# A change to a kernel

A Trainium2 kernel in raw Bass. Each change is traced through the code before it is run; then its result is given, and at the end why.

## The inputs

From the reference program:

~~~python
D_MODEL = 1024
BATCH = 1
SEQ = 512
DEPTH = 1
D_A = D_MODEL
K_A = 3
D_B = D_MODEL
K_B = 31
N_MEM = 256
N_HEADS = 4
HEAD_DIM = D_MODEL // N_HEADS
D_ATT = N_HEADS * HEAD_DIM
N_BRANCH = 3
D_FF = 2816
K_F = 3
EPS = 1e-6
IN_SPLITS = (3 * D_A, 3 * D_A + 2 * D_B, 3 * D_A + 2 * D_B + D_ATT)
D_IN = 3 * D_A + 2 * D_B + D_ATT + N_BRANCH * D_MODEL
N_MIXERS = 4
NEG = -1e30
BIG = 1e30
T5_BUCKETS = 32
T5_MAX_DIST = 128
ATTN_HEADS = 16
HEAD_DIM_2 = D_MODEL // ATTN_HEADS
KV_HEADS = 4
GQA = ATTN_HEADS // KV_HEADS
Q_BLOCK = 128
SWA_WINDOW = 128
RWKV_HEAD = 64
RWKV_HEADS = D_MODEL // RWKV_HEAD
RWKV_LORA_W = 64
RWKV_LORA_A = 64
RWKV_GN_EPS = 64e-5
NSA_CMP_LEN = 32
NSA_CMP_STRIDE = 16
NSA_CMP_HIDDEN = 128
NSA_SEL_LEN = 64
NSA_TOPK = 16
NSA_WINDOW = 512
NSA_SEL_QCHUNK = 64
LRU_WIDTH = 1280
LRU_BLOCKS = 16
LRU_BLOCK = LRU_WIDTH // LRU_BLOCKS
LRU_C = 8.0
CONV_WIDTH = 4
_drawn_inputs = setup_inputs
def setup_inputs(seed=0):
    out = dict(first_inputs(seed))
    for name, value in second_inputs(seed + 1).items():
        if name != "x":
            out[name + "_2"] = value
    return out
def setup_inputs(seed=0):
    import zlib
    import numpy as np
    out = dict(_drawn_inputs(seed))
    spreads = {}
    factors = {'norm_mix_g': 2.859,
     'norm_mem_g': 8.0,
     'b_gate': 8.0,
     'conv_b_bias': 4.177,
     'ln_b_g': 7.733,
     'ln_b_b': 8.0,
     'norm_ffn_g': 4.333,
     'norm_final_g': 2.913,
     'norm_g_2': 5.023,
     'a_sinks_2': 33.825}
    for name, (base, spread) in spreads.items():
        noise = np.random.default_rng([zlib.crc32(name.encode()), seed]).standard_normal(out[name].shape)
        drawn = base * np.exp(spread * noise) if base else spread * noise
        out[name] = __import__('jax').numpy.asarray(drawn.astype(out[name].dtype))
    for name, factor in factors.items():
        out[name] = (out[name] * factor).astype(out[name].dtype)
    return out
~~~

## The kernel

This version passes the check below. Parts that the changes do not touch are left out, as marked.

~~~python
from contextlib import ExitStack
import concourse.bass as bass
from concourse import mybir
F32 = mybir.dt.float32
F32R = mybir.dt.float32r
ALU = mybir.AluOpType
ACT = mybir.ActivationFunctionType
AX_X = mybir.AxisListType.X
P = 128
SEQ = 512
D = 1024
KT = D // P
MEM = 256
TAPS = 31
F_TILES = 22
HEADS_A, HEADS_B, KV_B = 4, 16, 4
# ... lines 17 to 20 left out
SLOTS = 4
R_KV = 0
R_LONG = 4
R_Q = 8
R_SHORT = 10
# ... lines 26 to 31 left out
R_QKV = 47
R_Z = 50
R_LAST = 52
ROUNDS = 54
DOWN_SKIPS = 4
# ... lines 37 to 41 left out
LN_MEAN = 4
LN_CENTRE = {5: (0, 1), 6: (2, 3), 7: (4, 5), 8: (6, 7)}
# ... lines 44 to 49 stand in the diff
                  ("gate_b", 3 * KT), ("short_w", 3 * KT), ("g_ffn", KT), ("ffn_w", 3 * 2 * F_TILES),
                  ("g_final", KT), ("g_second", KT), ("g_last", KT), ("sinks", HEADS_B)):
# ... lines 52 to 55 left out
def build(nc, weights, x, mem, params, consts, table, onehot, out):
    with ExitStack() as ctx:
        base = 16512
        top = [0]
        def sb(name, shape, dt, kb=None):
            n = 4
            for v in shape[1:]:
                n *= v
            if kb is None:
                at = TEMPS + top[0]
                top[0] += (n + 31) // 32 * 32
            else:
                at = int(kb * 1024)
            return nc.alloc_sbuf_tensor_at(name, shape, dt, offset=base + at)
        TEMPS = 185 * 1024
        def sem(name):
            return ctx.enter_context(nc.semaphore(name))
# ... lines 73 to 77 left out
        long_u = sb("long_u", [P, KT, SEQ + 1], F32, 80)
# ... lines 79 to 102 left out
        q2 = sb("q2", [P, KT, SEQ], F32, 129)
        k2 = sb("k2", [P, 2, SEQ], F32, 145)
        v2 = sb("v2", [P, 4, 2 * P], F32, 149)
        z = sb("z", [P, KT, SEQ], F32, 153)
        o2 = sb("o2", [P, KT, SEQ], F32, 48)
        o2_high = sb("o2_high", [P, KT, SEQ], F32R, 97)
        o2_low = sb("o2_low", [P, KT, SEQ], F32R, 113)
        x3 = sb("x3", [P, KT, SEQ], F32, 129)
        result = sb("result", [P, KT, SEQ], F32, 153)
        probs = sb("probs", [P, 4, 2 * P], F32, 177)
        probs_t = sb("probs_t", [P, 2, SEQ], F32, 181)
        sw_probs = [probs, sb("sw_probs1", [P, 4, 2 * P], F32, 169)]
        sw_probs_t = [probs_t, sb("sw_probs_t1", [P, 2, SEQ], F32, 173)]
        par = sb("par", [P, N_PARAMS], F32)
# ... lines 117 to 124 stand in the diff
        stat_col = sb("stat_col", [P, 8], F32)
        root_col = sb("root_col", [P, 8], F32)
        small = sb("small", [P, 6, 4], F32)
        sw_small = [small, sb("sw_small1", [P, 6, 4], F32), sb("sw_small2", [P, 6, 4], F32)]
        sw_probs.append(gate.rearrange("p a (b c) -> p (a b) c", b=2))
        gain2 = sb("gain2", [P, KT], F32)
        assert TEMPS + top[0] + base <= 229344, TEMPS + top[0] + base - 229344
        short_c = gate[:, 0, :]
        short_t = gate[:, 1, :]
# ... lines 134 to 140 stand in the diff
        neg_sb = sb("neg_sb", [HEADS_B, 3 * P], F32, 70)
        ones, ident = ones_sb[:, :], ident_sb[:, :]
        def col(name, j):
            return par[:, bass.ds(j + PARAMS[name], 1)]
        acc = ctx.enter_context(nc.psum_tensor("acc", [P, SLOTS, SEQ], F32))
        side = ctx.enter_context(nc.psum_tensor("side", [P, 4, SEQ], F32))
# ... lines 147 to 151 left out
        unit_done = sem("unit_done")
        taken = [sem(f"result_taken{s}") for s in range(SLOTS)]
# ... lines 154 to 157 left out
        pads_set = sem("pads_set")
# ... lines 159 to 168 left out
        act_low = sem("act_low")
        conv_step = sem("conv_step")
# ... lines 171 to 177 left out
        mean_done = sem("mean_done")
        mean_read = sem("mean_read")
# ... lines 180 to 207 left out
        gained_cleared = sem("gained_cleared")
# ... lines 209 to 222 left out
        sw_turned = sem("sw_turned")
        sw_turned_act = sem("sw_turned_act")
# ... lines 225 to 237 stand in the diff
        def older(step):
            return sum(1 for t in range(step) if t % 8 >= 2)
# ... lines 240 to 248 stand in the diff
            for i in range(2):
                sp.dma_start(mem_in[:, 4 * i:4 * i + 4, :], mem[:, 4 * i:4 * i + 4, :]).then_inc(mem_landed[i], 16)
# ... lines 251 to 260 left out
                sp.dma_start(out[:, j, :], result[:, j, :]).then_inc(stored, 16)
            sp.wait_ge(stored, 16 * KT)
# ... lines 263 to 269 stand in the diff
            pool.dma_start(table_sb[:, :], table).then_inc(tables_landed, 16)
            pool.dma_start(onehot_sb[:, :], onehot[0:32, :]).then_inc(tables_landed, 16)
# ... lines 272 to 282 left out
        def _(act):
            def round_high(m, s):
# ... lines 285 to 288 left out
                act.activation(w_high[:, s, :], raw[s][:, :], ACT.Copy).then_inc(weight_high, 1)
            def ahead(m, s):
                round_high(m + (s + 2) // 4, (s + 2) % 4)
# ... lines 292 to 321 left out
            for m in range(R_KV, R_LONG):
                for s in range(SLOTS):
# ... lines 324 to 330 left out
                    elif s % 2 == 1:
                        act.wait_ge(unit_done, 4 * m + s + 1)
                        at = 4 * P * (m - 2) + 2 * P * (s // 2)
                        for t in range(2):
                            act.activation(v_mem[:, t, at:at + 2 * P], acc[:, s - 1 + t, 0:2 * P], ACT.Copy)\
                               .then_inc(taken[s - 1 + t], 1)
# ... lines 337 to 345 left out
            with act.Fori(R_Q, R_SHORT) as m:
                for s in range(SLOTS):
                    ahead(m, s)
                    act.wait_ge(unit_done, 4 * m + (s + 1))
                    act.activation(q[:, 4 * m + (s - 4 * R_Q), :], acc[:, s, :], ACT.Copy,
                                   scale=1.0 / 16).then_inc(taken[s], 1)
            def attend(head, stage):
                if stage == 1:
                    act.wait_ge(scores_done, head + 1)
                    act.wait_ge(row_max, head + 1)
                    for t in range(4):
# ... lines 357 to 367 stand in the diff
                           .then_inc(o_high_done, 1)
            def short_body(i):
                for e in range(12):
                    m, s, tile, what = 3 * i + (R_SHORT + e // 4), e % 4, 4 * i + e // 3, e % 3
                    ahead(m, s)
                    attend(2 * i + e // 6, e % 6)
                    if what == 0:
                        act.wait_ge(unit_done, 4 * m + (s + 1))
                        at_least(act, short_step, 4 * tile - 3)
                        if tile == 0:
                            act.wait_ge(taken[1], R_SHORT)
                        act.activation(short_c, acc[:, s, :], ACT.Copy).then_inc(taken[s], 1)
                    if what == 2:
                        act.wait_ge(short_step, 4 * tile + 4)
                        act.activation(ya_high[:, tile, :], part[:, e // 3 % 2, :], ACT.Copy)\
# ... lines 383 to 388 stand in the diff
                    if s % 2 == 1:
                        gate_of(m, s // 2, col("gate_b", 2 * m + (s // 2 - 2 * first + KT * branch)))
                    if extra:
                        extra(m, s)
            def merge_high(m, s):
                if s % 2 == 1:
                    j = 2 * m + (s // 2 - 2 * R_MIX_B)
                    act.wait_ge(merge_done, j + (KT + 1))
                    act.activation(m_high[:, j, :], merged[:, j, :], ACT.Copy).then_inc(merged_high, 1)
            with act.Fori(R_MIX_A, R_MIX_C) as m:
                mix_round(m, R_MIX_A, 0)
            def ln_work(m, s):
# ... lines 401 to 406 left out
                for k in LN_TILES.get(i, ()):
                    act.wait_ge(ln_scaled, k + 1)
                    act.activation(part[:, k % 2, :], part[:, k % 2, :], ACT.Silu, bias=col("ln_b", k),
                                   scale=col("ln_g", k)).then_inc(ln_silu, 1)
                    act.wait_ge(ln_silu, k + 1)
                    act.activation(yb_high[:, k, :], part[:, k % 2, :], ACT.Copy).then_inc(ln_high, 1)
            for m in range(R_MIX_C, R_MIX_B):
                mix_round(m, R_MIX_C, 2, ln_work)
            with act.Fori(R_MIX_B, R_OUT) as m:
                mix_round(m, R_MIX_B, 1, merge_high)
            def residual_round(m, first, norm, src):
# ... lines 418 to 424 stand in the diff
                residual_round(m, R_OUT, N_FFN, x1)
            root(N_FFN)
            high_tiles(2 * KT, h_high, SEQ)
            def up_round(m):
                for s in range(SLOTS):
                    ahead(m, s)
# ... lines 431 to 433 left out
                    act.wait_ge(unit_done, 4 * m + (s + 1))
                    at_least(act, ffn_mul, 2 * m + (half - 2 * R_UP - 1))
                    act.activation(ffn_y[s], acc[:, s, :], ACT.Copy, scale=col("ffn_w", w)).then_inc(ffn_first, 1)
                    if s % 2 == 1:
                        act.wait_ge(taken[s - 1], m + 1)
                        act.activation(ffn_y[s - 1], ffn_y[s - 1], ACT.Silu).then_inc(ffn_silu, 1)
                        act.wait_ge(ffn_mul, j + 1)
                        act.activation(f_high[:, j, :], part[:, half, :], ACT.Copy).then_inc(ffn_high, 1)
# ... lines 442 to 444 left out
            def down_body(i):
                for e in range(12):
                    m, s, n = 3 * i + (R_DOWN + e // 4), e % 4, 4 * i + e // 3
                    ahead(m, s)
                    if e % 3 == 2:
                        act.wait_ge(taken[e // 3], i + (R_DOWN + 1))
# ... lines 451 to 458 left out
            act.activation(root_col[:, 4:8], stat_col[:, 4:8], ACT.Sqrt, scale=float(D)).then_inc(root2_done, 1)
            root(N_FINAL)
            high_tiles(3 * KT, xn_high, SEQ)
            for m in range(R_QKV, R_QKV + 2):
                for s in range(SLOTS):
                    ahead(m, s)
                    act.wait_ge(unit_done, 4 * m + s + 1)
                    act.activation(q2[:, 4 * (m - R_QKV) + s, :], acc[:, s, :], ACT.Copy, scale=1.0 / 8)\
                       .then_inc(taken[s], 1)
            m = R_QKV + 2
            for s in range(SLOTS):
# ... lines 470 to 472 left out
                act.wait_ge(unit_done, 4 * m + s + 1)
                if s < 2:
                    act.activation(k2[:, s, :], acc[:, s, :], ACT.Copy).then_inc(taken[s], 1)
                else:
                    for t in range(2):
# ... lines 478 to 488 stand in the diff
                act.wait_ge(sw_minus, step + 1)
                act.wait_ge(sw_step, 6 * step + 6)
                for r in range(4):
# ... lines 492 to 512 stand in the diff
            for m in range(R_LAST, ROUNDS):
                residual_round(m, R_LAST, N_LAST, x3)
            root(N_LAST)
        @block.tensor
        def _(pe):
            def product(m, s, moving, width=SEQ, blocks=range(KT), bank=None, first=True, last=True,
                        used=None, ready=None):
# ... lines 520 to 526 stand in the diff
                    for w, v in ((w_high, 0), (w_high, 1), (w_low, 0)):
                        mm = pe.matmul(acc[:, bank, 0:width], w[:, s, b * P:(b + 1) * P], moving[v][:, k, :],
                                       start=first and b == 0 and w is w_high and v == 0,
                                       stop=last and b == len(blocks) - 1 and w is w_low)
                mm.then_inc(unit_done, 1)
# ... lines 532 to 538 stand in the diff
                        for w, v in ((w_high, 0), (w_high, 1), (w_low, 0)):
                            mm = pe.matmul(acc[:, s + i, 0:width], w[:, s + i, k * P:(k + 1) * P],
                                           moving[v][:, k, :], start=k == 0 and w is w_high and v == 0,
                                           stop=k == KT - 1 and w is w_low)
                        if k == KT - 1:
                            mm.then_inc(unit_done, 1)
# ... lines 545 to 551 stand in the diff
                    for k in range(KT):
                        for v, w in ((0, w_high), (0, w_low), (1, w_high)):
                            mm = pe.matmul(acc[:, s + t // half, at:at + 2 * P], still[v][:, k, t * P:(t + 1) * P],
                                           w[:, s:s + 2, k * P:(k + 1) * P], start=k == 0 and v == 0 and w is w_high,
                                           stop=k == KT - 1 and v == 1)
                mm.then_inc(unit_done, 2)
            def total(norm, width):
                pe.wait_ge(square_added, KT * (norm + 1))
                for t in range(width // P):
                    mm = pe.matmul(side[:, 3, t:t + 1], sum_sq[:, t * P:(t + 1) * P], ones[:, 0:1],
                                   start=True, stop=True)
                mm.then_inc(stat_done, 1)
            def spread(norm, width):
                pe.wait_ge(root_done, norm + 1)
                for t in range(width // P):
                    mm = pe.matmul(side[:, 3, t * P:(t + 1) * P], root_col[:, t:t + 1].broadcast_to((P, P)), ident,
                                   start=True, stop=True)
                mm.then_inc(rstd_ready, 1)
# ... lines 570 to 575 left out
            for s in range(2, SLOTS):
                product(0, s, memory, MEM)
            total(N_X, SEQ)
            for s in range(SLOTS):
                product(1, s, memory, MEM)
                if s == 1:
                    spread(N_X, SEQ)
# ... lines 583 to 590 stand in the diff
                if stage == 0:
                    for s in range(SLOTS):
                        pe.wait_ge(taken[s], R_SHORT)
                    at_least(pe, o_low_done, 2 * head)
                    for t in range(4):
                        for d in range(2):
                            mm = pe.matmul(side[:, t // 2, MEM * (t % 2):MEM * (t % 2) + MEM],
# ... lines 598 to 604 stand in the diff
                    for t in range(4):
                        for b in range(2):
# ... lines 607 to 613 stand in the diff
                        for b in range(2):
                            mm = pe.matmul(side[:, d, :], v_mem[:, b, (2 * head + d) * P:(2 * head + d + 1) * P],
                                           probs_t[:, b, :], start=b == 0, stop=b == 1)
                    mm.then_inc(pv_done, 1)
# ... lines 618 to 626 left out
            with pe.Fori(R_MIX_A, R_MIX_C) as m:
                mix_round(m, (ya_high, ya_low))
            pe.wait_ge(o_low_done, KT)
            for m in range(R_MIX_C, R_MIX_B):
                for s in range(SLOTS):
                    product(m, s, h if s % 2 == 0 else (o_high, o_low))
# ... lines 633 to 639 stand in the diff
                        spread(N_LN, SEQ)
            product(R_MIX_B, 0, h)
            product(R_MIX_B, 1, (yb_high, yb_low), ready=(ln_low, 0))
            product(R_MIX_B, 2, h)
            product(R_MIX_B, 3, (yb_high, yb_low))
            with pe.Fori(R_MIX_B + 1, R_OUT) as m:
# ... lines 646 to 659 left out
            def down_body(i):
                for e in range(12):
                    m, s = 3 * i + (R_DOWN + e // 4), e % 4
                    blocks = (range(0, 8), range(8, 15), range(15, 22))[e % 3]
# ... lines 664 to 674 left out
            for t in range(SEQ // P):
                mm = pe.matmul(side[:, 2, t:t + 1], sum_gained[:, t * P:(t + 1) * P], ones[:, 0:1],
                               start=True, stop=True)
            mm.then_inc(gained_stat, 1)
            pe.wait_ge(root2_done, 1)
            for t in range(SEQ // P):
                mm = pe.matmul(side[:, 2, t * P:(t + 1) * P], root_col[:, 4 + t:5 + t].broadcast_to((P, P)), ident,
                               start=True, stop=True)
            mm.then_inc(rstd2_ready, 1)
            xn = (xn_high, xn_low)
            two(R_QKV, 0, xn, (act_low, 3 * KT))
            spread(N_FINAL, SEQ)
            for s in range(2, SLOTS):
                product(R_QKV, s, xn)
            for s in range(SLOTS):
                product(R_QKV + 1, s, xn)
# ... lines 691 to 699 stand in the diff
            def scores(step):
                g, p, at, n, blocks = window_of(step)
                at_least(pe, sw_step, 6 * (step - 2) + 4)
                for r in range(4):
                    mm = pe.matmul(side[:, 2 * (step % 2) + r // 2, MEM * (r % 2) + P * blocks[0]:MEM * (r % 2) + MEM],
                                   q2[at:at + 64, 4 * p + r, n * P:(n + 1) * P],
                                   k2[at:at + 64, p, (n - 1 + blocks[0]) * P:(n + 1) * P], start=True, stop=True)
                mm.then_inc(sw_scores, 1)
            def turn(step):
                blocks = window_of(step)[4]
                pe.wait_ge(sw_ready, step + 1)
                at_least(pe, sw_turned_act, step)
                at_least(pe, sw_turned_dve, older(step))
                for b in blocks:
                    for r in range(4):
# ... lines 715 to 740 stand in the diff
                product(R_LAST, s, (o2_high, o2_low))
            for s in range(SLOTS):
                product(R_LAST + 1, s, (o2_high, o2_low))
# ... lines 744 to 746 left out
        def _(dve):
# ... lines 748 to 753 left out
            def ahead(m, s):
                take_low(m + (s + 2) // 4, (s + 2) % 4)
# ... lines 756 to 772 left out
            def scale_tile(first, k, src, gain, width):
                dve.scalar_tensor_tensor(part[:, k % 2, 0:width], src, col(gain, k), side[:, 3, 0:width],
                                         ALU.mult, ALU.mult).then_inc(scaled, 1)
            def low_tile(first, k, high, low, width):
                dve.wait_ge(act_high, first + k + 1)
                dve.tensor_tensor(low[:, k, :], part[:, k % 2, 0:width], high[:, k, :].bitcast(F32), ALU.subtract)\
                   .then_inc(act_low, 1)
            def scale_all(norm, first, src, gain, high, low, width):
                dve.wait_ge(rstd_ready, norm + 1)
                for k in range(KT):
                    at_least(dve, act_low, first + k - 1)
                    scale_tile(first, k, src[:, k, :], gain, width)
                    if k:
                        low_tile(first, k - 1, high, low, width)
                low_tile(first, KT - 1, high, low, width)
            taps = list(range(1, TAPS)) + [0]
            def conv(tile, ops):
# ... lines 790 to 803 stand in the diff
                        dve.scalar_tensor_tensor(conv_acc[:, shift:SEQ], long_u[:, tile, 1:SEQ + 1 - shift], w,
                                                 conv_acc[:, shift:SEQ], ALU.mult, ALU.add).then_inc(conv_step, 1)
# ... lines 806 to 812 stand in the diff
            dve.wait_ge(par_landed, 48)
            mean_square(N_MEM, MEM)
# ... lines 815 to 817 left out
            for m in range(R_KV, R_LONG):
# ... lines 819 to 830 left out
            with dve.Fori(R_LONG, R_Q) as m:
                for s in range(SLOTS):
                    ahead(m, s)
                    if s % 2 == 1:
                        half = s // 2
                        dve.wait_ge(taken[s - 1], m + 1)
                        dve.wait_ge(unit_done, 4 * m + (s + 1))
                        dve.tensor_tensor(long_u[:, 2 * m + (half - 2 * R_LONG), 1:SEQ + 1], acc[:, s, :],
                                          gate[:, half, :], ALU.mult).then_inc(taken[s], 1)
            dve.wait_ge(pads_set, 2)
            for s in (1, 3):
                dve.wait_ge(taken[s], R_Q)
# ... lines 843 to 851 left out
            def attend(head, stage):
                if stage == 1:
                    dve.wait_ge(scores_done, head + 1)
                    dve.tensor_reduce(small[:, 0, :], side[:, 0:2, :].rearrange("p a (b c) -> p (a b) c", b=2),
                                      AX_X, ALU.max, negate=True).then_inc(row_max, 1)
                if stage == 2:
                    dve.wait_ge(exp_done, 4 * head + 4)
                    dve.reciprocal(small[:, 2, :], small[:, 1, :]).then_inc(recip_rows, 1)
                    dve.wait_ge(recip_rows, head + 1)
# ... lines 861 to 871 stand in the diff
                        dve.tensor_tensor(o_low[:, 2 * head + d, :], side[:, d, :],
                                          o_high[:, 2 * head + d, :].bitcast(F32), ALU.subtract)\
                           .then_inc(o_low_done, 1)
            def short_body(i):
                for e in range(12):
# ... lines 877 to 881 left out
                    if what == 1:
                        dve.wait_ge(taken[(s - 1) % 4], m + (1 if s else 0))
                        dve.wait_ge(unit_done, 4 * m + (s + 1))
                        at_least(dve, short_step, n)
                        dve.tensor_tensor(short_t, acc[:, s, :], short_c, ALU.mult).then_inc(short_step, 1)
# ... lines 887 to 889 left out
                        for shift in (1, 2):
# ... lines 891 to 894 left out
                            ins.then_inc(short_step if shift == 1 else taken[s], 1)
                    if what == 2:
                        dve.wait_ge(unit_done, 4 * m + (s + 1))
                        dve.wait_ge(taken[(s - 1) % 4], m + (1 if s else 0))
                        at_least(dve, short_low, tile - 1)
                        dve.tensor_tensor(part[:, t % 2, :], acc[:, s, :], short_y, ALU.mult).then_inc(short_step, 1)
                        dve.wait_ge(short_step, n + 4)
                        dve.memset(small[:, 5, 0:1], 0.0).then_inc(taken[s], 1)
                        dve.wait_ge(short_high, tile + 1)
                        dve.tensor_tensor(ya_low[:, tile, :], part[:, t % 2, :], ya_high[:, tile, :].bitcast(F32),
                                          ALU.subtract).then_inc(short_low, 1)
# ... lines 906 to 911 stand in the diff
                    if s % 2 == 1:
                        half = s // 2
                        j = 2 * m + (half - 2 * first)
                        dve.wait_ge(taken[s - 1], m + 1)
                        dve.wait_ge(unit_done, 4 * m + (s + 1))
                        if kind == 0:
                            dve.tensor_tensor(merged[:, j, :], acc[:, s, :], gate[:, half, :], ALU.mult)\
                               .then_inc(taken[s], 1)
                        else:
# ... lines 921 to 926 left out
                            dve.memset(small[:, 5, 0:1], 0.0).then_inc(taken[s], 1)
# ... lines 928 to 933 left out
            def ln_work(m, s):
                i = 4 * (m - R_MIX_C) + s
                if i <= CONV_ENDS:
                    rest = steps * KT - 8 * CONV_Q - CONV_SHORT - 16 * CONV_A
# ... lines 938 to 948 stand in the diff
                if i == LN_ROOT:
# ... lines 950 to 982 left out
            def up_round(m):
                for s in range(SLOTS):
# ... lines 985 to 990 left out
                    dve.scalar_tensor_tensor(y[:, 1:SEQ], acc[:, s, 0:SEQ - 1], col("ffn_w", w + 1), y[:, 1:SEQ],
                                             ALU.mult, ALU.add).then_inc(ffn_step, 1)
                    dve.wait_ge(ffn_step, 4 * m + (s + 1 - 4 * R_UP))
                    dve.scalar_tensor_tensor(y[:, 2:SEQ], acc[:, s, 0:SEQ - 2], col("ffn_w", w), y[:, 2:SEQ],
                                             ALU.mult, ALU.add).then_inc(taken[s], 1)
                    if s % 2 == 1:
                        dve.wait_ge(taken[s], m + 1)
                        dve.wait_ge(ffn_silu, j + 1)
                        at_least(dve, ffn_low, j - 1)
                        dve.tensor_tensor(part[:, half, :], ffn_y[s - 1], y, ALU.mult).then_inc(ffn_mul, 1)
# ... lines 1001 to 1006 left out
            def down_body(i):
                for e in range(12):
                    m, s, n = 3 * i + (R_DOWN + e // 4), e % 4, 4 * i + e // 3
                    ahead(m, s)
                    if e % 3 == 2:
                        dve.wait_ge(unit_done, 4 * m + (s + 1))
                        dve.tensor_tensor(x2[:, n, :], acc[:, e // 3, :], x1[:, n, :], ALU.add)\
                           .then_inc(taken[e // 3], 1)
# ... lines 1015 to 1024 stand in the diff
            dve.tensor_tensor(gain2[:, :], g_final, g_second, ALU.mult).then_inc(gain2_done, 1)
            down_body(0)
            dve.wait_ge(strip_done, 1)
            dve.tensor_tensor(strip[:, :], side[0:HEADS_B, 2, 0:3 * P], neg_sb[:, :], ALU.add).then_inc(strip_ready, 1)
# ... lines 1029 to 1034 left out
            dve.scalar_tensor_tensor(stat_col[:, 4:8], stat_col[:, 0:4], EPS * D, side[:, 2, 0:4],
                                     ALU.mult, ALU.add).then_inc(second_step, 1)
# ... lines 1037 to 1042 left out
            for k in range(KT):
                at_least(dve, act_low, 3 * KT + k - 1)
                dve.scalar_tensor_tensor(part[:, k % 2, :], x2[:, k, :], gain2[:, k:k + 1], side[:, 2, :],
                                         ALU.mult, ALU.mult).then_inc(scaled, 1)
# ... lines 1047 to 1053 stand in the diff
                    if k == 0:
                        continue
                    if k == 1:
                        dve.wait_ge(rstd_ready, N_FINAL + 1)
                    if k <= KT:
                        k -= 1
                        dve.scalar_tensor_tensor(y_res[:, k, :], x2[:, k, :], col("g_final", k), side[:, 3, :],
                                                 ALU.mult, ALU.mult).then_inc(y_ready, 1)
            dve.wait_ge(bias_landed, 16)
            def biased(step):
# ... lines 1064 to 1068 left out
                for r in range(4):
                    at = MEM * (r % 2)
# ... lines 1071 to 1077 left out
                dve.tensor_scalar(sm[:, 0, :], sm[:, 5, :], -1.0, None, ALU.mult).then_inc(sw_minus, 1)
                dve.tensor_tensor(sm[:, 2, :], sink, sm[:, 5, :], ALU.subtract).then_inc(sw_step, 1)
            def normalised(step):
# ... lines 1081 to 1083 left out
                dve.tensor_tensor(sm[:, 4, :], sm[:, 1, :], sm[:, 2, :], ALU.add).then_inc(sw_sum, 1)
                dve.wait_ge(sw_sum, step + 1)
                dve.reciprocal(sm[:, 4, :], sm[:, 4, :]).then_inc(sw_recip, 1)
                dve.wait_ge(sw_recip, step + 1)
                dve.tensor_tensor(pr[:, :, lo:], pr[:, :, lo:],
# ... lines 1089 to 1094 stand in the diff
            def gated_low_of(k):
                dve.wait_ge(gated_high, k + 1)
                dve.tensor_tensor(o2_low[:, k, :], part[:, k % 2, :], o2_high[:, k, :].bitcast(F32), ALU.subtract)\
                   .then_inc(gated_low, 1)
            biased(0)
# ... lines 1100 to 1112 stand in the diff
                    gated_low_of(GATE_EARLY[step - 1])
                if step in GATE_EARLY:
                    gate_tile(GATE_EARLY[step])
# ... lines 1116 to 1126 left out
            for k in range(KT):
                dve.scalar_tensor_tensor(result[:, k, :], x3[:, k, :], col("g_last", k), side[:, 3, :],
                                         ALU.mult, ALU.mult).then_inc(result_ready, 1)
# ... lines 1130 to 1201 left out
~~~

## The check

Each version is built for the chip and then run in the instruction-level simulator with its race detector on. The run must end, and the outputs must be finite and agree with the reference within bounds. A version can fail by a data race, a semaphore race, a deadlock, NaN or inf, wrong values, a read of memory that it has not written, or a refusal by the build. The simulator fills memory that was never written with NaN and refuses most reads of bytes that still belong to an earlier tile.

## Change 1, to the kernel above

~~~diff
--- before.py
+++ after.py
@@ -44,6 +44,7 @@
 LN_TOTAL = 9
 LN_ROOT = 10
 LN_TILES = {11: (0, 1), 12: (2, 3), 13: (4, 5), 14: (6, 7)}
+Z_BANK = 3
 PARAMS = {}
 _at = 0
 for _name, _n in (("g_mix", KT), ("g_mem", KT), ("long_w", KT * TAPS), ("long_b", KT), ("ln_g", KT), ("ln_b", KT),
@@ -117,8 +118,9 @@
         ones_sb = sb("ones_sb", [P, P], F32)
         ident_sb = sb("ident_sb", [P, P], F32, 96.25)
         gate = sb("gate", [P, 2, SEQ], F32)
-        conv_acc = sb("conv_acc", [P, SEQ], F32)
-        conv_sum = sb("conv_sum", [P, SEQ], F32)
+        convs = sb("convs", [P, 2, SEQ], F32)
+        conv_acc, conv_sum = convs[:, 0, :], convs[:, 1, :]
+        sw_probs_t.append(convs)
         part = sb("part", [P, 2, SEQ], F32)
         square = sb("square", [P, 2, SEQ], F32)
         sum_sq = sb("sum_sq", [P, SEQ], F32)
@@ -134,7 +136,7 @@
         short_y = square[:, 0, :]
         mean = conv_sum
         sum_gained = conv_sum
-        ffn_y = [gate[:, 0, :], gate[:, 1, :], conv_acc[:, :], conv_sum[:, :]]
+        ffn_y = [gate[:, 0, :], gate[:, 1, :], conv_acc, conv_sum]
         strip = sb("strip", [HEADS_B, 3 * P], F32, 64)
         table_sb = sb("table_sb", [32, HEADS_B], F32, 66)
         onehot_sb = sb("onehot_sb", [32, 3 * P], F32, 68)
@@ -225,13 +227,18 @@
         sw_turned_dve = sem("sw_turned_dve")
         sw_pv = sem("sw_pv")
         sw_out = sem("sw_out")
+        z_silu = sem("z_silu")
         gated = sem("gated")
         gated_high = sem("gated_high")
         gated_low = sem("gated_low")
         result_ready = sem("result_ready")
         stored = sem("stored")
-        def uses(m):
-            return m - DOWN_SKIPS if isinstance(m, int) and m >= R_QKV else m
+        def uses(m, s):
+            if not isinstance(m, int) or m < R_QKV:
+                return m
+            if m < R_LAST:
+                return m - DOWN_SKIPS
+            return R_Z - DOWN_SKIPS + m - R_LAST + (KT if s == Z_BANK else 0)
         def at_least(eng, s, n):
             if not isinstance(n, int) or n > 0:
                 eng.wait_ge(s, n)
@@ -240,9 +247,9 @@
         GATE_EARLY = {10: 0, 11: 1, 12: 2, 13: 3}
         def take_window(act, it):
             p, n = it // 4, it % 4
-            act.wait_ge(sw_pv, 2 * it + 2)
+            act.wait_ge(sw_pv, it + 1)
             act.activation(o2[:, 4 * p:4 * p + 4, n * P:(n + 1) * P],
-                           acc[:, 2 + it % 2, :].rearrange("p (r c) -> p r c", r=4), ACT.Copy).then_inc(sw_out, 1)
+                           acc[:, 2, :].rearrange("p (r c) -> p r c", r=4), ACT.Copy).then_inc(sw_out, 1)
         block = ctx.enter_context(nc.Block())
         @block.sync
         def _(sp):
@@ -263,7 +270,7 @@
         @block.gpsimd
         def _(pool):
             pool.memset(long_u[:, :, 0:1], 0.0).then_inc(pads_set, 1)
-            pool.memset(conv_sum[:, :], 0.0).then_inc(pads_set, 1)
+            pool.memset(conv_sum, 0.0).then_inc(pads_set, 1)
             pool.wait_ge(ln_low, KT)
             pool.dma_start(x1[:, :, :], x).then_inc(x_again, 16)
             pool.wait_ge(unit_done, 4 * R_DOWN)
@@ -357,11 +364,12 @@
                         act.activation(probs[:, t, :], side[:, t // 2, MEM * (t % 2):MEM * (t % 2) + MEM], ACT.Exp,
                                        bias=small[:, 0, t:t + 1], accum_out=small[:, 1, t:t + 1])\
                            .then_inc(exp_done, 1)
-                if stage == 3:
+                if stage == 4:
                     act.wait_ge(probs_turned, head + 1)
                     at_least(act, pv_done, head)
                     act.activation(probs_t[:, 0, :], side[:, 2, :], ACT.Copy).then_inc(turned_act, 1)
-                if stage == 5:
+                if stage == 0 and head:
+                    head -= 1
                     act.wait_ge(pv_done, head + 1)
                     for d in range(2):
                         act.activation(o_high[:, 2 * head + d, :], side[:, d, :], ACT.Copy)\
@@ -383,6 +391,7 @@
                            .then_inc(short_high, 1)
             for i in range(2):
                 short_body(i)
+            attend(HEADS_A, 0)
             def mix_round(m, first, branch, extra=None):
                 for s in range(SLOTS):
                     ahead(m, s)
@@ -418,7 +427,7 @@
                 for s in range(SLOTS):
                     ahead(m, s)
                     n = 4 * m + (s - 4 * first)
-                    act.wait_ge(taken[s], uses(first) + 1 + (m - first))
+                    act.wait_ge(taken[s], uses(first, s) + 1 + (m - first))
                     at_least(act, square_added, n + (KT * norm - 1))
                     act.activation(square[:, s % 2, :], src[:, n, :], ACT.Square).then_inc(squared, 1)
             with act.Fori(R_OUT, R_UP) as m:
@@ -478,11 +487,6 @@
                         act.activation(v2[:, 2 * t:2 * t + 2, :],
                                        acc[:, 2 + t, :].rearrange("p (a c) -> p a c", a=2), ACT.Copy)\
                            .then_inc(taken[2 + t], 1)
-            for m in range(R_Z, R_LAST):
-                for s in range(SLOTS):
-                    ahead(m, s)
-                    act.wait_ge(unit_done, 4 * m + s + 1)
-                    act.activation(z[:, 4 * (m - R_Z) + s, :], acc[:, s, :], ACT.Silu).then_inc(taken[s], 1)
             def exps(step):
                 lo = 0 if step % 8 >= 2 else P
                 pr, sm = sw_probs[step % 3], sw_small[step % 3]
@@ -492,21 +496,34 @@
                     act.activation(pr[:, r, lo:], pr[:, r, lo:], ACT.Exp, bias=sm[:, 0, r:r + 1],
                                    accum_out=sm[:, 1, r:r + 1]).then_inc(sw_exp, 1)
                 act.activation(sm[:, 2, :], sm[:, 2, :], ACT.Exp).then_inc(sw_exp, 1)
+            def silus(tiles):
+                for k in tiles:
+                    act.activation(z[:, k, :], z[:, k, :], ACT.Silu).then_inc(z_silu, 1)
             for step in range(3):
                 exps(step)
             for step in range(2 * KT):
+                if step % 2 == 0:
+                    ahead(R_Z + step // 8, step // 2 % 4)
                 act.wait_ge(sw_turned, step + 1)
-                at_least(act, sw_pv, step - 1)
-                act.activation(sw_probs_t[step % 2][:, 1, :], acc[:, 1, :], ACT.Copy).then_inc(sw_turned_act, 1)
-                if step % 2 == 1 and step > 1:
-                    take_window(act, step // 2 - 1)
+                at_least(act, sw_pv, (step - 3) // 2 + 1)
+                act.activation(sw_probs_t[step % 3][:, 1, :], acc[:, 1, :], ACT.Copy).then_inc(sw_turned_act, 1)
                 if step + 3 < 2 * KT:
                     exps(step + 3)
+                if step % 2 == 1:
+                    j = step // 2
+                    act.wait_ge(unit_done, 4 * R_Z + j + 1)
+                    act.activation(z[:, j, :], acc[:, Z_BANK, :], ACT.Copy).then_inc(taken[Z_BANK], 1)
+                    act.wait_ge(taken[Z_BANK], uses(R_Z, 0) + j + 1)
+                    if j:
+                        take_window(act, j - 1)
+                if step == min(GATE_EARLY) - 1:
+                    silus(range(4))
                 if step in GATE_EARLY:
                     k = GATE_EARLY[step]
                     act.wait_ge(gated, k + 1)
                     act.activation(o2_high[:, k, :], part[:, k % 2, :], ACT.Copy).then_inc(gated_high, 1)
             take_window(act, KT - 1)
+            silus(range(4, KT))
             for k in range(4, KT):
                 act.wait_ge(gated, k + 1)
                 act.activation(o2_high[:, k, :], part[:, k % 2, :], ACT.Copy).then_inc(gated_high, 1)
@@ -520,7 +537,7 @@
                 bank = s if bank is None else bank
                 pe.wait_ge(weight_low, 4 * m + (s + 1))
                 if first:
-                    at_least(pe, taken[bank], uses(m) if used is None else used)
+                    at_least(pe, taken[bank], uses(m, bank) if used is None else used)
                 for b, k in enumerate(blocks):
                     if ready:
                         pe.wait_ge(ready[0], ready[1] + k + 1)
@@ -532,7 +549,7 @@
             def two(m, s, moving, ready, width=SEQ):
                 for i in range(2):
                     pe.wait_ge(weight_low, 4 * m + (s + i + 1))
-                    at_least(pe, taken[s + i], uses(m))
+                    at_least(pe, taken[s + i], uses(m, s + i))
                 for k in range(KT):
                     pe.wait_ge(ready[0], ready[1] + k + 1)
                     for i in range(2):
@@ -545,7 +562,7 @@
             def rows(m, s, still, tiles):
                 pe.wait_ge(weight_low, 4 * m + (s + 2))
                 for i in range(2):
-                    at_least(pe, taken[s + i], uses(m))
+                    at_least(pe, taken[s + i], uses(m, s + i))
                 half = tiles // 2
                 for t in range(tiles):
                     at = 2 * P * (t % half)
@@ -583,8 +600,10 @@
             for m in range(R_KV + 2, R_LONG):
                 for s in (0, 2):
                     rows(m, s, memory, 2)
-            pe.wait_ge(act_low, 2 * KT)
-            with pe.Fori(R_LONG, R_SHORT) as m:
+            two(R_LONG, 0, h, (act_low, KT))
+            for s in range(2, SLOTS):
+                product(R_LONG, s, h)
+            with pe.Fori(R_LONG + 1, R_SHORT) as m:
                 for s in range(SLOTS):
                     product(m, s, h)
             def attend(head, stage):
@@ -598,7 +617,7 @@
                                            q[:, 2 * head + d, t * P:(t + 1) * P], k_mem[:, 2 * head + d, :],
                                            start=d == 0, stop=d == 1)
                     mm.then_inc(scores_done, 1)
-                if stage == 2:
+                if stage == 3:
                     pe.wait_ge(probs_ready, 4 * head + 4)
                     at_least(pe, turned_act, head)
                     at_least(pe, turned_dve, head)
@@ -607,7 +626,7 @@
                             mm = pe.transpose(side[:, 2 + b, t * P:(t + 1) * P], probs[:, t, b * P:(b + 1) * P],
                                               ident)
                     mm.then_inc(probs_turned, 1)
-                if stage == 4:
+                if stage == 5:
                     pe.wait_ge(turned_act, head + 1)
                     pe.wait_ge(turned_dve, head + 1)
                     for d in range(2):
@@ -633,7 +652,7 @@
                     i = 4 * (m - R_MIX_C) + s
                     if i == LN_MEAN:
                         pe.wait_ge(conv_step, 32 * KT)
-                        pe.matmul(side[:, 2, :], ones, conv_sum[:, :], start=True, stop=True).then_inc(mean_done, 1)
+                        pe.matmul(side[:, 2, :], ones, conv_sum, start=True, stop=True).then_inc(mean_done, 1)
                     if i == LN_TOTAL:
                         total(N_LN, SEQ)
                     if i == LN_ROOT:
@@ -691,9 +710,6 @@
             for s in range(2):
                 product(R_QKV + 2, s, xn)
             rows(R_QKV + 2, 2, xn, 4)
-            for m in range(R_Z, R_LAST):
-                for s in range(SLOTS):
-                    product(m, s, xn)
             def window_of(step):
                 g, n = 2 * (step // 8) + step % 2, step % 8 // 2
                 return g, g // 2, 64 * (g % 2), n, (0, 1) if n else (1,)
@@ -715,26 +731,31 @@
                         mm = pe.transpose(acc[:, b, r * P:(r + 1) * P], sw_probs[step % 3][:, r, b * P:(b + 1) * P],
                                           ident)
                 mm.then_inc(sw_turned, 1)
-            def outputs(step):
-                g, p, at, n, blocks = window_of(step)
-                pe.wait_ge(sw_turned_act, step + 1)
-                at_least(pe, sw_turned_dve, older(step + 1))
-                at_least(pe, sw_out, step // 2 - 1)
+            def outputs(it):
+                step = 2 * it
+                n, blocks = window_of(step)[3:]
+                pe.wait_ge(sw_turned_act, step + 2)
+                at_least(pe, sw_turned_dve, older(step + 2))
+                at_least(pe, sw_out, it)
                 for b in blocks:
-                    mm = pe.matmul(acc[at:at + 64, 2 + step // 2 % 2, :], v2[:, n - 1 + b, g * 64:(g + 1) * 64],
-                                   sw_probs_t[step % 2][:, b, :], start=b == blocks[0], stop=b == 1)
+                    for e in range(2):
+                        g, _, at = window_of(step + e)[:3]
+                        mm = pe.matmul(acc[at:at + 64, 2, :], v2[:, n - 1 + b, g * 64:(g + 1) * 64],
+                                       sw_probs_t[(step + e) % 3][:, b, :], start=b == blocks[0], stop=b == 1)
                 mm.then_inc(sw_pv, 1)
             for s in range(SLOTS):
-                pe.wait_ge(taken[s], uses(R_Z))
+                pe.wait_ge(taken[s], uses(R_Z, s))
             for step in range(3):
                 scores(step)
-            for s in range(SLOTS):
-                pe.wait_ge(taken[s], uses(R_LAST))
             for step in range(2 * KT):
                 turn(step)
+                if step % 2 == 0:
+                    j = step // 2
+                    product(R_Z + j // 4, j % 4, xn, bank=Z_BANK, used=uses(R_Z, 0) + j)
                 if step + 3 < 2 * KT:
                     scores(step + 3)
-                outputs(step)
+                if step % 2 == 1:
+                    outputs(step // 2)
             pe.wait_ge(sw_out, KT)
             two(R_LAST, 0, (o2_high, o2_low), (gated_low, 0))
             for s in range(2, SLOTS):
@@ -790,14 +811,14 @@
                 for n in ops:
                     if n == TAPS:
                         dve.wait_ge(conv_step, 32 * tile + n)
-                        dve.tensor_tensor(conv_sum[:, :], conv_sum[:, :], long_u[:, tile, 1:SEQ + 1], ALU.add)\
+                        dve.tensor_tensor(conv_sum, conv_sum, long_u[:, tile, 1:SEQ + 1], ALU.add)\
                            .then_inc(conv_step, 1)
                         continue
                     shift = taps[n]
                     w = col("long_w", TAPS * tile + (TAPS - 1 - shift))
                     if n == 0:
                         at_least(dve, conv_step, 32 * tile)
-                        dve.tensor_scalar(conv_acc[:, :], long_u[:, tile, 0:SEQ], w, col("long_b", tile),
+                        dve.tensor_scalar(conv_acc, long_u[:, tile, 0:SEQ], w, col("long_b", tile),
                                           ALU.mult, ALU.add).then_inc(conv_step, 1)
                     elif shift:
                         dve.wait_ge(conv_step, 32 * tile + n)
@@ -806,7 +827,7 @@
                     else:
                         dve.wait_ge(conv_step, 32 * tile + n)
                         dve.scalar_tensor_tensor(long_u[:, tile, 1:SEQ + 1], long_u[:, tile, 1:SEQ + 1], w,
-                                                 conv_acc[:, :], ALU.mult, ALU.add).then_inc(conv_step, 1)
+                                                 conv_acc, ALU.mult, ALU.add).then_inc(conv_step, 1)
             dve.memset(sum_sq[:, :], 0.0).then_inc(sum_cleared, 1)
             for k in range(KT):
                 add_square(N_MEM, k, k % 2, MEM)
@@ -861,11 +882,12 @@
                     for t in range(4):
                         dve.tensor_scalar(probs[:, t, :], probs[:, t, :], small[:, 2, t:t + 1], None, ALU.mult)\
                            .then_inc(probs_ready, 1)
-                if stage == 3:
+                if stage == 4:
                     dve.wait_ge(probs_turned, head + 1)
                     at_least(dve, pv_done, head)
                     dve.tensor_copy(probs_t[:, 1, :], side[:, 3, :]).then_inc(turned_dve, 1)
-                if stage == 5:
+                if stage == 0 and head:
+                    head -= 1
                     dve.wait_ge(pv_done, head + 1)
                     for d in range(2):
                         dve.wait_ge(o_high_done, 2 * head + (d + 1))
@@ -906,6 +928,7 @@
                     conv_by(8 * CONV_Q + (12 * i + e + 1) * CONV_SHORT // 24)
             for i in range(2):
                 short_body(i)
+            attend(HEADS_A, 0)
             def mix_round(m, first, kind, extra=None):
                 for s in range(SLOTS):
                     ahead(m, s)
@@ -938,11 +961,11 @@
                     conv_by(steps * KT - rest * (CONV_ENDS - i) // (CONV_ENDS + 1))
                 if i == LN_MEAN:
                     dve.wait_ge(mean_done, 1)
-                    dve.tensor_scalar(mean[:, :], side[:, 2, :], 1.0 / D, None, ALU.mult).then_inc(mean_read, 1)
+                    dve.tensor_scalar(mean, side[:, 2, :], 1.0 / D, None, ALU.mult).then_inc(mean_read, 1)
                     dve.wait_ge(mean_read, 1)
                 if i in LN_CENTRE:
                     for k in LN_CENTRE[i]:
-                        dve.tensor_tensor(long_u[:, k, 1:SEQ + 1], long_u[:, k, 1:SEQ + 1], mean[:, :],
+                        dve.tensor_tensor(long_u[:, k, 1:SEQ + 1], long_u[:, k, 1:SEQ + 1], mean,
                                           ALU.subtract).then_inc(centred, 1)
                     for k in LN_CENTRE[i]:
                         add_square(N_LN, k, k % 2)
@@ -1015,10 +1038,10 @@
                         add_square(N_FINAL, n, e // 3 % 2)
                         dve.wait_ge(gained_squared, n + 1)
                         at_least(dve, gained_added, n)
-                        dve.tensor_tensor(sum_gained[:, :], sum_gained[:, :], gate[:, e // 3 % 2, :], ALU.add)\
+                        dve.tensor_tensor(sum_gained, sum_gained, gate[:, e // 3 % 2, :], ALU.add)\
                            .then_inc(gained_added, 1)
             dve.wait_ge(ffn_mul, F_TILES)
-            dve.memset(sum_gained[:, :], 0.0).then_inc(gained_cleared, 1)
+            dve.memset(sum_gained, 0.0).then_inc(gained_cleared, 1)
             dve.wait_ge(gained_cleared, 1)
             g_final = par[:, PARAMS["g_final"]:PARAMS["g_final"] + KT]
             g_second = par[:, PARAMS["g_second"]:PARAMS["g_second"] + KT]
@@ -1047,7 +1070,7 @@
                 if k:
                     low_tile(3 * KT, k - 1, xn_high, xn_low, SEQ)
             low_tile(3 * KT, KT - 1, xn_high, xn_low, SEQ)
-            for m in range(R_QKV, R_LAST):
+            for m in range(R_QKV, R_Z):
                 for s in range(SLOTS):
                     ahead(m, s)
                     k = 4 * (m - R_QKV) + s
@@ -1089,6 +1112,7 @@
                                   sm[:, 4, :].unsqueeze(2).broadcast_to((P, 4, 2 * P - lo)), ALU.mult)\
                    .then_inc(sw_ready, 1)
             def gate_tile(k):
+                dve.wait_ge(z_silu, k + 1)
                 dve.wait_ge(sw_out, 4 * (k // 4) + 4)
                 at_least(dve, gated_low, k - 1)
                 dve.tensor_tensor(part[:, k % 2, :], o2[:, k, :], z[:, k, :], ALU.mult).then_inc(gated, 1)
@@ -1100,13 +1124,13 @@
             biased(1)
             normalised(0)
             biased(2)
-            for s in range(SLOTS):
-                dve.wait_ge(taken[s], uses(R_LAST))
             for step in range(2 * KT):
+                if step % 2 == 0:
+                    ahead(R_Z + step // 8, step // 2 % 4)
                 if step % 8 >= 2:
                     dve.wait_ge(sw_turned, step + 1)
-                    at_least(dve, sw_pv, step - 1)
-                    dve.tensor_copy(sw_probs_t[step % 2][:, 0, :], acc[:, 0, :]).then_inc(sw_turned_dve, 1)
+                    at_least(dve, sw_pv, (step - 3) // 2 + 1)
+                    dve.tensor_copy(sw_probs_t[step % 3][:, 0, :], acc[:, 0, :]).then_inc(sw_turned_dve, 1)
                 if step + 1 < 2 * KT:
                     normalised(step + 1)
                 if step - 1 in GATE_EARLY:
~~~

### Trace

1. Hunks in order.
 - `Z_BANK = 3` is new. `convs` merges `conv_acc` and `conv_sum` and becomes a third `sw_probs_t`.
 - `z_silu` is added. `uses(m, s)` becomes per bank.
 - `take_window` reads bank 2 only and waits `sw_pv >= it + 1`.
 - Memory attention stages move by one: turning 2 to 3, the copies 3 to 4, PV 4 to 5, evacuation to the next head's stage 0.
 - The R_Z rounds leave the loops before attention on ACT, PE and DVE. They become eight products into bank 3, issued inside the windowed attention loop.
 - The Silu becomes a Copy, then an in-place Silu.
 - PE starts R_LONG with `two` in place of the wait on `act_low`.
 - `outputs` handles two steps at once, and `gate_tile` waits `z_silu`.

2. `convs` and space. Two [P, SEQ] tensors become one [P, 2, SEQ], 4096 bytes per partition either way, so there is no growth. `sum_gained` is last read by the PE column sums before `gained_stat`, and `ffn_y` ends with the up rounds. Both precede attention. Closed.

3. Counts of `taken`. `uses(R_Z, s)` = 50 - 4 = 46 for each bank. Product j waits `taken[3] >= 46 + j`, and ACT's Copy of tile j raises it to 47 + j, ending at 54. `uses(R_LAST, 3)` = 46 + 52 - 52 + 8 = 54, and the other banks give 46. `unit_done` still rises by one per product from 200, so `4 * R_Z + j + 1` matches. Closed.

4. Do the weights deadlock? `ahead(R_Z + step // 8, step // 2 % 4)` at step 2j prepares unit j + 2. Units 0 and 1 come from the last R_QKV round, whose DVE loop still runs through `R_Z - 1`. Product j at PE step 2j needs unit j, prepared at step 2j - 4, and bank 3 emptied at ACT step 2j - 1. ACT's `exps(2j + 2)` there needs scores issued at PE step 2j - 1, which is earlier. No cycle appears.

5. The `sw_probs_t` ring. Writing step 3 waits `sw_pv >= (3 - 3)//2 + 1` = 1, and `outputs(0)` reads steps 0 and 1. Step 4 waits 1, step 5 waits 2, step 10 waits 4 (`outputs(3)` reads steps 6 and 7, and slot 10 % 3 = 7 % 3). Step 15 waits 7, and `outputs(6)` read step 12. `outputs(it)` waits `sw_turned_act >= 2*it + 2`. The ring holds.

6. Bank 2. `outputs(it)` waits `sw_out >= it`, and `take_window(it - 1)` runs at ACT step 2*it + 1 after `exps(2*it + 4)`, whose scores PE issues before `outputs(it)`. The two groups per block write partitions 0-63 and 64-127. The Trainium skill's PSUM page makes the zero region bank by quadrant, so neither start flag clears the other's bits. Closed.

7. `z`. ACT copies tile j, then waits `taken[3] >= 46 + j + 1`, so the Silu sees finished copies. `silus(range(4))` falls at step 9, after tiles 0-4, and `sw_out` reaches 4 in that step. `gate_tile(0)` at step 10 waits both. The rest run after the loop. Closed.

8. `side` at the start of scores. The R_Z products formerly stood before the scores. Now PE's last weight wait is unit (49, 3), taken by DVE at k = 9, after the last `y_res` read of `side[:, 3, :]` at k = 8 in the DVE's FIFO. The order still goes through `weight_low`.

9. Lifetime of `xn`. Formerly all R_Z products were issued before `scores(0)`, and `for s in range(SLOTS): pe.wait_ge(taken[s], uses(R_LAST))` stood before the turns, with the same wait on DVE. Both waits are removed. Now `product(R_Z + j // 4, j % 4, xn, bank=Z_BANK, ...)` reads all eight tiles of `xn_high` and `xn_low` at PE steps 0, 2, ..., 14. Does any buffer written in attention share their bytes? Their allocation lines are left out, but the printed offsets bound where they can be.

10. Space in KiB per partition below TEMPS = 185. Printed tenants live in attention: `o2` 48-64, `o2_high` 97-113, `o2_low` 113-129, `q2` 129-145, `k2` 145-149, `v2` 149-153, `z` 153-169, second probability set 169-177, `probs` and `probs_t` 177-185. What remains is 0-48 and 64-97, 81 in all. It must hold `w_high` and `w_low` (four slots of 1024 words each, 16 + 16), the raw weights being streamed, `y_res` (eight 2-KiB tiles, 16), the windowed bias and `ident`. Above 185 the limit leaves 229344 - 16512 - 189440 = 23392 bytes. `gate`, `convs`, `part` and `square` at 4096 each, `sum_sq` at 2048 and `ones_sb` at 512 take 18944 before `par`, so no 16-KiB tensor fits there.

11. `xn_high` and `xn_low` need 32 more. Weights 32, `y_res` 16 and `xn` 32 come to 80 of 81, before raw weights (16 for four slots of 1024 words) and the bias, which needs several KiB for 16 heads. So `xn` cannot lie wholly in unlisted space; it shares bytes with a tensor written in attention. The fit that suits the old order is 97-129, under `o2_high` and `o2_low`, dead until gating.

12. What then orders the early gated tiles? `GATE_EARLY = {10: 0, 11: 1, 12: 2, 13: 3}`. At ACT step 10, `act.activation(o2_high[:, k, :], part[:, k % 2, :], ACT.Copy)` waits only `gated >= 1`. That needs `z_silu >= 1` and `sw_out >= 4`, from step 9, when only products 0-4 are known complete. Products 5, 6 and 7 at PE steps 10, 12 and 14 still read every `xn` tile. No wait by ACT or DVE covers their `unit_done`. ACT's step-11 wait covers product 5, after tile 0 is written, and products 6 and 7 come later still.

13. Could another placement escape? Tiles 4-7 of `o2_high` and `o2_low` are safe, since their gating needs `z_silu >= 5`, after all eight products. They offer 16 KiB; 81 + 16 = 97 is below 32 + 16 + 16 + 32 plus the bias. Bytes shared with `o2` are written from ACT step 3, and those of 169-185 from the first `biased`, both sooner.

14. Memory attention. At stage 0 of the next head, PE's scores wait `o_low_done >= 2 * head`, which ACT and DVE supply in their own stage 0 before their stage 1 waits. `attend(HEADS_A, 0)` evacuates the last head. `two(R_LONG, 0, h, (act_low, KT))` waits tile by tile to 16. Both close.

15. Forecast: the counts, rings and bank orders hold. The fault is the longer reading life of `xn` against attention's early writes into the same SBUF bytes, chiefly `o2_high` tiles 0-3, with no wait between PE's reads and ACT's writes. The address rests on the space account, since the allocation line is left out. Wrong values would follow, but the unordered access is met first, so a data race is expected.

Verdict before the run: it fails with a data race (chance of passing: 17 in 100).

### Result

The version read memory that it had not written, or went out of bounds.

~~~text
RuntimeError: Attempt to read data for sbuf tensor xn_high_80 (id: 37) accessed memory that's potentially conflicting with
  - o2_high_87 (line 70, 
~~~

## Trying a fix

Step 12 found it: `xn_high` is the tensor being read, and the conflicting `o2_high` is what ACT fills early from step 10, while products 5 to 7 remain. The cut message hides the tile. Repair: finish all eight products before `GATE_EARLY` opens, keeping the gating order and left-out tail.

~~~diff
--- before.py
+++ after.py
@@ -503,6 +503,6 @@
                 exps(step)
             for step in range(2 * KT):
-                if step % 2 == 0:
-                    ahead(R_Z + step // 8, step // 2 % 4)
+                if step < KT:
+                    ahead(R_Z + step // 4, step % 4)
                 act.wait_ge(sw_turned, step + 1)
                 at_least(act, sw_pv, (step - 3) // 2 + 1)
@@ -510,11 +510,10 @@
                 if step + 3 < 2 * KT:
                     exps(step + 3)
-                if step % 2 == 1:
-                    j = step // 2
-                    act.wait_ge(unit_done, 4 * R_Z + j + 1)
-                    act.activation(z[:, j, :], acc[:, Z_BANK, :], ACT.Copy).then_inc(taken[Z_BANK], 1)
-                    act.wait_ge(taken[Z_BANK], uses(R_Z, 0) + j + 1)
-                    if j:
-                        take_window(act, j - 1)
+                if step < KT:
+                    act.wait_ge(unit_done, 4 * R_Z + step + 1)
+                    act.activation(z[:, step, :], acc[:, Z_BANK, :], ACT.Copy).then_inc(taken[Z_BANK], 1)
+                    act.wait_ge(taken[Z_BANK], uses(R_Z, 0) + step + 1)
+                if step % 2 == 1 and step > 1:
+                    take_window(act, step // 2 - 1)
                 if step == min(GATE_EARLY) - 1:
                     silus(range(4))
@@ -750,7 +749,6 @@
             for step in range(2 * KT):
                 turn(step)
-                if step % 2 == 0:
-                    j = step // 2
-                    product(R_Z + j // 4, j % 4, xn, bank=Z_BANK, used=uses(R_Z, 0) + j)
+                if step < KT:
+                    product(R_Z + step // 4, step % 4, xn, bank=Z_BANK, used=uses(R_Z, 0) + step)
                 if step + 3 < 2 * KT:
                     scores(step + 3)
@@ -1126,6 +1124,6 @@
             biased(2)
             for step in range(2 * KT):
-                if step % 2 == 0:
-                    ahead(R_Z + step // 8, step // 2 % 4)
+                if step < KT:
+                    ahead(R_Z + step // 4, step % 4)
                 if step % 8 >= 2:
                     dve.wait_ge(sw_turned, step + 1)
~~~

Product 7 now runs at PE step 7, and ACT waits its `unit_done` there, before any `o2_high` write; `gated_high` carries that order to `o2_low`. Unit j + 2 is prepared at step j, and bank 3 is emptied at step j - 1 for product j, so no cycle appears. `taken[3]` still ends at 54. The risk is a left-out wait in the weight path, or a fault after step 12 that the refusal hid; a pass is likely. Chance of passing: 80 in 100.

The patched version passed the check.

The pass confirms that the shared bytes are safe once product 7 is done before ACT's step 10; it was not run on a chip. The patch cures the fault and keeps the products in the loop, but leaves steps 8 to 15 without one to overlap. Any pacing that ends product 7 before that step would serve. The cause's "products 5 to 7 remain" is most likely false: product 5 precedes `scores(13)`, whose results ACT's `exps(13)` needs before that copy.

## Why change 1 failed

At step 10 ACT writes gated tile 0. Its step-11 `sw_turned_act` copy comes later in the same queue, which the Trainium skill's PSUM page calls strict FIFO. On PE, `turn(12)` waits `at_least(pe, sw_turned_act, step)`, that is 12, the value which the step-11 copy gives. Only then does `product(R_Z + j // 4, j % 4, xn, bank=Z_BANK, ...)` run for j = 6. Its first matmul reads tile 0, so the first read to fail is likely this one. The allocation line of `xn_high` is left out: that its tile 0 lies on the bytes of gated tile 0 is inferred from the message and the space account. The read follows the overwrite on every schedule: it is a read of overwritten bytes and not a race.

Before the change all R_Z products were issued ahead of the turns, and PE and DVE waited `taken[s]` for `uses(R_LAST)`.

A chip would be harmed: the code's own order makes products 6 and 7 multiply overwritten words.

The trace in hindsight. Steps 9 to 12 found the right bytes and the right early writes, but step 12 stopped at "No wait by ACT or DVE covers their `unit_done`" and step 15 took that for an unordered pair. The opposite direction was never tested: whether PE's later product waits on ACT. The wait in `turn`, ahead of the product in the same step, shows that it does. Step 15 is most likely right only for gated tiles 1 and 3. Tile 1, written at the end of ACT's step 11, has no printed wait that orders it against product 6, and tile 3, written at the end of step 13, has none against product 7, but product 6 reads tile 0 first.

Step 12 most likely errs as well in having product 5 still read when tile 0 is written. ACT runs `exps(step + 3)` before the gated copy of step 10, PE issues the scores behind it after product 5, and the Trainium skill's TensorE page has matmuls complete in program order. The lines of `biased` that take the scores are left out. In the patched version the question falls away, since ACT waits for all eight products by its step 7.

To carry over. When a change moves reads later, into code that also fills a buffer sharing their operand's bytes, check waits in both directions: a semaphore chain from the overwrite to the later read makes it a certain read of overwritten bytes, not a race.
